# A change to a kernel

A Trainium2 kernel in raw Bass. Each change is traced through the code before it is run; then its result is given, and at the end why.

## The inputs

From the reference program:

~~~python
D_MODEL = 1024
BATCH = 1
SEQ = 512
DEPTH = 2
DEC_BATCH = 1
DEC_SEQ = 32
PAST_LEN = 256
CHUNK = 64
PLE_DIM = 256
EPS = 1e-6
GM_CHUNK = 128
GM_GROUPS = 8
GM_DIM = D_MODEL
GM_GDIM = GM_DIM // GM_GROUPS
SSM_HEADS = 16
SSM_HEAD_DIM = 64
SSM_DIM = SSM_HEADS * SSM_HEAD_DIM
SSM_GROUPS = 2
SSM_STATE = 128
SSM_CONV = 4
SSM_CONV_DIM = SSM_DIM + 2 * SSM_GROUPS * SSM_STATE
RET_HEADS = 8
RET_DK = 128
RET_DV = 256
RET_QK = RET_HEADS * RET_DK
RET_V = RET_HEADS * RET_DV
ROPE_BASE = 10000.0
D_FF = 2816
FFN_CONV = 3
IN0 = 2 * GM_DIM + SSM_DIM + SSM_CONV_DIM + SSM_HEADS
MIX0 = GM_DIM + SSM_DIM
IN1 = 2 * RET_QK + 2 * RET_V
SPLIT0 = (GM_DIM, 2 * GM_DIM, 2 * GM_DIM + SSM_DIM, 2 * GM_DIM + SSM_DIM + SSM_CONV_DIM)
SPLIT1 = (RET_QK, 2 * RET_QK, 2 * RET_QK + RET_V)
kernel_name = 'chunk_causal_gmlp_ssd_retention_convffn_step'
~~~

The reference program's inputs, by name, type and shape:

~~~text
x_prompt: float32 [1, 512, 1024]
x_sample: float32 [1, 32, 1024]
state_ssm_conv: float32 [1, 3, 1536]
state_ssm: float32 [1, 16, 64, 128]
state_ret: float32 [1, 8, 128, 256]
state_ffn_conv: float32 [2, 1, 2, 2816]
p_prompt: float32 [2, 1, 512, 256]
p_sample: float32 [2, 1, 32, 256]
norm_mix: float32 [2, 1024]
norm_ffn: float32 [2, 1024]
norm_ple: float32 [2, 1024]
norm_final: float32 [1024]
l0_w_in: float32 [1024, 4624]
gm_v_gain: float32 [1024]
gm_w_s: float32 [8, 128, 128]
gm_b_s: float32 [8, 128]
ssm_conv_w: float32 [4, 1536]
ssm_conv_b: float32 [1536]
ssm_dt_bias: float32 [16]
ssm_a_log: float32 [16]
ssm_d: float32 [16]
ssm_norm: float32 [1024]
l0_w_out: float32 [2048, 1024]
l1_w_in: float32 [1024, 6144]
ret_norm: float32 [2048]
l1_w_out: float32 [2048, 1024]
ffn_w_gate: float32 [2, 1024, 2816]
ffn_w_up: float32 [2, 1024, 2816]
ffn_conv_w: float32 [2, 3, 2816]
ffn_conv_b: float32 [2, 2816]
ffn_w_down: float32 [2, 2816, 1024]
ple_w_gate: float32 [2, 1024, 1024]
ple_w_proj: float32 [2, 256, 1024]
~~~

## The kernel

This version passes the check below. Parts that the changes do not touch are left out, as marked.

~~~python
import numpy as np
P = 128
TP, TS = 512, 32
T = TP + TS
HALF = 256
D = 1024
KD = D // P
D_FF = 2816
FT = D_FF // P
FFN_PARTS = (8, 8, 6)
GROUPS = 8
SH, SP_, SN = 16, 64, 128
XBC = (SH * SP_ + 2 * 2 * SN) // P
RH, RDK, RDV = 8, 128, 256
PAST = 256
CH = 128
NC = TP // CH
# ... lines 18 to 77 left out
def build(nc, A, O):
# ... lines 79 to 81 left out
    F = mybir.dt.float32
    R = mybir.dt.float32r
# ... lines 84 to 99 left out
    with ctx:
        def sb(name, cols, dt=F):
            return ctx.enter_context(nc.sbuf_tensor(name, [P, cols], dt))
        sems = {}
        def sem(name):
            if name not in sems:
                sems[name] = ctx.enter_context(nc.semaphore(name))
            return sems[name]
        x = sb("x", KD * T)
        op_hi, op_lo = [sb("op0_hi", KD * T, R)], [sb("op0_lo", KD * T, R)]
        early = nc.sbuf_base
# ... lines 111 to 117 stand in the diff
        SLAB = 8 * P
        w_raw = sb("w_raw", RING * SLAB)
        w_hi = sb("w_hi", RING * SLAB, R)
        w_lo = sb("w_lo", RING * SLAB, R)
        vec = sb("vec", NVEC)
        rstd = sb("rstd", T)
        ident = sb("ident", P)
# ... lines 125 to 130 stand in the diff
        ffn_state = sb("ffn_state", 2 * FT * 2)
        ffn_tail = sb("ffn_tail", 2 * FT * 4)
        head_rows = sb("head_rows", 3 * SH)
# ... lines 134 to 143 stand in the diff
            def take(self, n):
                v = arena[:, self.at:self.at + n]
                self.at += n
                assert self.at <= ARENA, self.at
                return v
        V_OVER = GROUPS * VT - KD * T
        bc_tok = arena[:, 0:512]
        NP_ = (NC + 1) * SH
        xbc = arena[:, V_OVER:V_OVER + XBC * T]
# ... lines 153 to 159 stand in the diff
        r = Region(temps)
        xpad = r.take(2 * (T + 6))
        conv = r.take(2 * (T + 3))
        w_spatial, bs_pad = r.take(D), r.take(D)
        dt_t = r.take(T)
        r = Region(temps)
        x_tok, xs, xsd, y_tok, mix = (r.take(n) for n in (D, D, D, D, 2 * 512))
        z_buf = arena[:, temps:temps + 2 * T]
        s_prompt, s_sample = r.take(D), r.take(D)
        (dt_b, da, cs, ecs, dte, etot, p_d) = (r.take(NP_) for _ in range(7))
        ms_v = ssq[:, 0:(NC + 1) * GROUPS]
# ... lines 171 to 182 left out
        dmat = r.take(RH * CH)
        qdec = r.take(RH * CH)
# ... lines 185 to 189 left out
        sc = r.take(NC * CH + TS)
# ... lines 191 to 195 left out
        proj = ctx.enter_context(nc.psum_tensor("proj", [P, 4, 512], F))
        Q = ctx.enter_context(nc.psum_tensor("Q", [P, 4, 512], F))
# ... lines 198 to 201 left out
        consts_in = sem("consts_in")
        stored = sem("stored")
        def part(buf, n, lo, size, pitch=T):
            if isinstance(n, int):
                return buf[:, n * pitch + lo:n * pitch + lo + size]
            return buf[:, ds((n * pitch + lo).v, size)]
# ... lines 208 to 211 left out
        def four(ap):
            return ap.rearrange("p (a b) -> p a b", a=4)
        def out_prompt(g, rows=P):
            q = g.mod(2)
            return proj[0:rows, 2 * q:2 * q + 2, 0:HALF]
        def out_sample(g, rows=P):
# ... lines 218 to 225 left out
        def slab(pe, ph, n, ops, ready=None, k0=0, ks=None):
# ... lines 227 to 231 left out
            for m in range(ph.m):
# ... lines 233 to 235 left out
                for k in ks:
                    if ready:
                        pe.wait_ge(ready[0], ready[1] + k)
                    lo = slot * SLAB + (k * ph.m + m) * P
                    passes = ((w_hi, op_hi[ops]), (w_hi, op_lo[ops]), (w_lo, op_hi[ops]))
                    for j, (w, o) in enumerate(passes):
                        for half in range(2):
                            size = HALF if half == 0 else HALF + TS
                            at = (k0 + k) * T + half * HALF
                            last = nc.tensor.matmul(proj[:, 2 * g.mod(2) + half, 0:size], w[:, lo:lo + P],
                                                    o[:, at:at + size], start=(k == 0 and j == 0),
                                                    stop=(k == ph.kt - 1 and j == 2))
                if ph.kt - 1 in ks:
                    last.then_inc(tile_done, 1)
        def mean_square(pe, name, free=()):
            pe.wait_ge(nsem("ssq"), ncount(name, "ssq", KD))
# ... lines 252 to 256 left out
        def split_high(act, s):
# ... lines 258 to 261 left out
            nc.scalar.activation(w_hi[:, c:c + width], w_raw[:, c:c + width], ACT.Copy).then_inc(w_hi_done, 1)
# ... lines 263 to 277 left out
        def act_root(act, name):
            act.wait_ge(nsem("ms"), ncount(name, "ms", 1))
            nc.scalar.activation(rstd_root[:, 0:HALF], Q[:, 2, 0:HALF], ACT.Sqrt, bias=eps[:, 0:1], scale=1.0 / D)
            nc.scalar.activation(rstd_root[:, HALF:T], Q[:, 3, 0:HALF + TS], ACT.Sqrt, bias=eps[:, 0:1],
                                 scale=1.0 / D).then_inc(nsem("root"), 1)
# ... lines 283 to 286 left out
        def act_operand(act, name, n, src):
            gain, ops = NORM[name]
            nc.scalar.activation(part(op_hi[ops], n, 0, T), src, ACT.Copy, scale=col(gain, n))\
# ... lines 290 to 294 left out
                act.wait_ge(nsem("ssq"), ncount(name, "ssq", n + -1))
            nc.scalar.activation(sq[:, q * T:(q + 1) * T], src, ACT.Square).then_inc(nsem("sq"), 1)
        def dve_operand(dve, name, n, src):
            gain, ops = NORM[name]
            dve.wait_ge(nsem("hi"), ncount(name, "hi", n + 1))
            nc.vector.scalar_tensor_tensor(out=part(op_lo[ops], n, 0, T), in0=src, scalar=col(gain, n),
                                           in1=part(op_hi[ops], n, 0, T), op0=ALU.mult, op1=ALU.subtract)\
                .then_inc(nsem("lo"), 1)
# ... lines 303 to 311 left out
                pool.wait_ge(nsem("ssq"), ncount(name, "ssq", n))
            nc.gpsimd.tensor_tensor(ssq[:, :], ssq[:, :], sq[:, q * T:(q + 1) * T], ALU.add)\
                .then_inc(nsem("ssq"), 1)
# ... lines 315 to 328 left out
        U_FIRST = 4
        WARM = 8
        V_SCALED = {1: (0, 1, 2), 3: (3, 4, 5), 4: (6, 7)}
        SSD_PIECES = ((1, 1, 5, 2, 2),) * NC + ((1, 1, 5, 2, 3),)
        SSD_MIXED = ((), (2,), (3,), (5,), (6,))
# ... lines 334 to 340 stand in the diff
                head("heads_a", At(1, 2, i), 0)
                head("heads_a", At(2, 2, i), 0)
            between()
            for h in (5, 6, 7):
# ... lines 345 to 348 left out
        def _(sp):
            def load(dst, src):
                sp.dma_start(dst, src).then_inc(consts_in, 16)
# ... lines 352 to 375 left out
            first(1)
            load(ones[:, :], A["ones"])
            load(ident[:, :], A["ident"])
            first(2)
# ... lines 380 to 386 stand in the diff
            sp.dma_start(s_sample, A["ssm_state"]).then_inc(sem("s_in_loaded"), 16)
            weights("v", RING)
            weights("u")
            for name in ("xbc", "outa", "z", "outb", "gu00"):
# ... lines 391 to 420 left out
        def _(pool):
            sub, mul = ALU.subtract, ALU.mult
# ... lines 423 to 431 left out
            pool.wait_ge(sem("wdt_hi"), 1)
            nc.gpsimd.tensor_tensor(w_dt_lo[:, :], w_dt[:, :], w_dt_hi[:, :], sub).then_inc(sem("wdt_lo"), 1)
            phase("v")
# ... lines 435 to 440 stand in the diff
                    pool.wait_ge(sem("y_turned"), 2 * p)
                c = NC if p == 0 else p - 1
                three = lambda b, n: b[0:rows, 0:n * SP_].rearrange("p (h q) -> p h q", h=n)
                nc.gpsimd.tensor_tensor(three(y_tok, SH), three(x_tok, SH),
                                        head_rows[0:rows, 2 * SH:3 * SH].unsqueeze(2).broadcast_to([rows, SH, SP_]),
                                        mul).then_inc(sem("y_skip"), 1)
                pool.wait_ge(sem("xs_done"), p + 1)
                if p:
                    pool.wait_ge(sem("st_mm"), 2 * p)
# ... lines 450 to 459 stand in the diff
            phase("outb", lambda n: pool_square(pool, "n_ffn0", n))
            for layer in range(2):
                if layer:
# ... lines 463 to 497 left out
        def _(act):
            def run(dst, src, f, signal=None, **kw):
                ins = nc.scalar.activation(dst, src, f, **kw)
                if signal:
                    ins.then_inc(sem(signal), 1)
                return ins
# ... lines 504 to 519 left out
            for k in range(KD):
                act.wait_ge(sem(f"x_in{k}"), 16)
                run(part(op_hi[0], k, 0, T), part(x, k, 0, T), ACT.Copy, scale=col("mix0", k)).then_inc(nsem("hi"), 1)
# ... lines 523 to 529 left out
            run(w_dt_hi[:, :], w_dt[:, :], ACT.Copy, "wdt_hi")
# ... lines 531 to 549 left out
            def ya_high(g):
                act.wait_ge(sem("gm_ya"), 2 * g + 2)
                run(part(op_hi[1], g, 0, T), ya[:, (g % 2) * T:(g % 2 + 1) * T], ACT.Copy, "gm_hi")
            for n in range(KD):
# ... lines 554 to 558 left out
                if n == 1:
                    act.wait_ge(sem("gm_sum"), GROUPS)
                    run(ms_v, ms_v, ACT.Sqrt, "gm_root", bias=eps[:, 0:1], scale=1.0 / P)
                    act.wait_ge(consts_in, 16 * N_CONSTS)
                    run(a_row[:, :], head_rows[:, SH:2 * SH], ACT.Exp)
                    act.wait_ge(sem("dt_bias"), 1)
# ... lines 565 to 570 stand in the diff
                    run(dte, dte, ACT.Exp)
                    run(etot, etot, ACT.Exp, "decays")
                if n == 5:
                    act.wait_ge(sem("gm_vn"), GROUPS)
                    tok = v_tok[0:TS, :].rearrange("p (g e) -> p g e", g=GROUPS)
                    act.dma_start(O["gm_v"].rearrange("p (g e) -> p g e", g=GROUPS), tok[:, :, TP:VT])\
                        .then_inc(sem("gm_v_out"), 16)
                if n > U_FIRST:
                    ya_high(n - U_FIRST - 1)
            def conv_first(n):
# ... lines 581 to 584 left out
                run(conv[:, q * (T + 3):(q + 1) * (T + 3)], xpad[:, at:at + T + 3], ACT.Identity, "x_tap",
                    bias=col("ssm_b", n), scale=col("ssm_w", n))
            def conv_out(n):
# ... lines 588 to 590 left out
                run(part(conv_tail, n, 0, 6, 6).rearrange("p (a b) -> p a b", a=2), tail[:, :, TS:TS + 3], ACT.Copy,
# ... lines 592 to 595 left out
            late = KD - U_FIRST
            for n in range(XBC):
                split_ahead(act, PH["xbc"], At(n))
                conv_first(n)
                if n <= GROUPS - late:
# ... lines 601 to 605 left out
            def chunk(p, rows):
# ... lines 607 to 611 left out
                run(x_tok[0:rows, 0:512], Q[0:rows, 0, :], ACT.Copy, "x_copied")
                act.wait_ge(sem("x_turned"), 3 * p + 2)
                run(x_tok[0:rows, 512:D], Q[0:rows, 1, :], ACT.Copy, "x_copied")
                act.wait_ge(sem("x_turned"), 3 * p + 3)
                q2 = Q[0:rows, 2, :]
                if rows == CH:
                    run(bc_tok[0:rows, :], q2, ACT.Copy, "x_copied")
                else:
                    run(bc_tok[0:rows, 0:256], q2[:, 0:256], ACT.Copy)
                    run(two(bc_tok[0:rows, 256:512])[:, :, 0:rows], two(q2[:, 256:512])[:, :, 0:rows], ACT.Copy,
# ... lines 622 to 651 left out
            for layer in range(2):
                if layer:
# ... lines 654 to 677 left out
                    def head(name, h, h0):
# ... lines 679 to 683 left out
                        last = not h.k and h.c == RH - 1
# ... lines 685 to 772 left out
        def _(pe):
            def mm(out, w, o, start=True, stop=True):
                return nc.tensor.matmul(out, w, o, start=start, stop=stop)
# ... lines 776 to 786 left out
            def v_turn(g):
                q = g % 2
                pe.wait_ge(sem("v_gelu"), g + 1)
                if g >= 2:
                    pe.wait_ge(sem("gm_sq"), g - 1)
                    pe.wait_ge(sem("v_gained"), g - 1)
# ... lines 793 to 795 left out
                for c in range(NC):
                    nc.tensor.transpose(Q[:, 2 * q, c * CH:(c + 1) * CH], v[:, c * CH:(c + 1) * CH], ident[:, :])
                nc.tensor.transpose(Q[0:TS, 2 * q + 1, 0:P], v[:, TP:T], ident[:, :]).then_inc(sem("v_turned"), 1)
            def first_slab():
                def one_pass(w, o, j, signal):
                    for k in range(KD):
                        if signal:
                            pe.wait_ge(signal, k + 1)
                        for half in range(2):
                            size = HALF if half == 0 else HALF + TS
                            at = k * T + half * HALF
                            last = mm(proj[:, half, 0:size], w[:, k * P:(k + 1) * P], o[:, at:at + size],
                                      start=(k == 0 and j == 0), stop=(k == KD - 1 and j == 2))
                    return last
                pe.wait_ge(sem("warm"), 1)
                for _ in range(WARM):
                    mm(Q[:, 3, 0:HALF], rstd[:, 0:P], rstd[:, 0:HALF])
                pe.wait_ge(w_hi_done, 1)
                one_pass(w_hi, op_hi[0], 0, nsem("hi"))
                one_pass(w_hi, op_lo[0], 1, nsem("lo"))
# ... lines 816 to 818 left out
            for n in range(KD):
# ... lines 820 to 823 left out
                if n == 1:
                    pe.wait_ge(consts_in, 16 * N_CONSTS)
# ... lines 826 to 830 left out
            pe.wait_ge(sem("wdt_lo"), 1)
            qd_ = DT_GROUP % 2
            for k in range(KD):
                for j, (w, o) in enumerate(((w_dt_hi, op_hi[0]), (w_dt_hi, op_lo[0]), (w_dt_lo, op_hi[0]))):
                    for half in range(2):
                        size = HALF + TS * half
                        at = k * T + half * HALF
                        last = mm(proj[0:SH, 2 * qd_ + half, 0:size], w[:, k * SH:(k + 1) * SH], o[:, at:at + size],
                                  start=(k == 0 and j == 0), stop=(k == KD - 1 and j == 2))
            last.then_inc(tile_done, 1)
            def spatial(g):
                pe.wait_ge(sem("gm_vn"), g + 1)
# ... lines 843 to 862 stand in the diff
                    v_turn(KD - 1)
                elif n == 1:
                    pe.wait_ge(tile_read, DT_GROUP + 1)
                    pe.wait_ge(sem("gm_sq"), KD - 1)
                    pe.wait_ge(sem("v_gained"), KD - 1)
                    for c in range(NC + 1):
                        rows = CH if c < NC else TS
                        last = nc.tensor.transpose(Q[0:rows, 0, c * SH:(c + 1) * SH], dt_t[0:SH, c * CH:c * CH + rows],
# ... lines 871 to 880 stand in the diff
                    cs_sums()
            for n in range(XBC):
                slab(pe, PH["xbc"], At(n), 0)
                if KD - U_FIRST + n < GROUPS:
                    spatial(KD - U_FIRST + n)
            slab(pe, PH["outa"], At(0), 1, (sem("gm_lo"), 1))
# ... lines 887 to 891 left out
            def chunk(p, rows):
                c = NC if p == 0 else p - 1
                cols = lambda f: xbc[:, f * T + c * CH:f * T + c * CH + rows]
                state = s_sample if p == 0 else s_prompt
                hc = c * SH
                if p == 0:
                    pe.wait_ge(sem("x_silu"), XBC)
                    pe.wait_ge(sem("gm_ya"), 2 * GROUPS)
                else:
                    pe.wait_ge(sem("y_stored"), 2 * p)
                for half in range(2):
                    for f in range(4):
                        last = nc.tensor.transpose(Q[0:rows, half, f * P:(f + 1) * P], cols(4 * half + f), ident[:, :])
                    last.then_inc(sem("x_turned"), 1)
# ... lines 906 to 909 left out
                for g in range(2):
                    last = mm(Q[0:rows, 2, 256 + g * P:256 + g * P + rows], cols(8 + g), cols(10 + g))
                last.then_inc(sem("x_turned"), 1)
                def rows_of_cs(b):
                    if b == 1:
# ... lines 915 to 926 stand in the diff
                        pe.wait_ge(sem("x_copied"), 3 * p + 2)
                    for j in range(4):
                        h = 4 * b + j
                        m = mix[0:rows, (b % 2) * 512 + j * P:(b % 2) * 512 + j * P + rows]
                        last = mm(Q[0:rows, b // 2, (h % 8) * SP_:(h % 8 + 1) * SP_], m,
                                  xs[0:rows, h * SP_:(h + 1) * SP_])
                    last.then_inc(sem("y_mm"), 1)
# ... lines 934 to 947 left out
                for g in range(2):
                    mm(Q[0:rows, 2 + g, :], cols(10 + g), state[:, g * 512:(g + 1) * 512]).then_inc(sem("y_off"), 1)
                pe.wait_ge(sem("xsd_done"), p + 1)
                for g in range(2):
                    pe.wait_ge(sem("y_scaled"), 2 * p + g + 1)
                    mm(Q[:, 2 + g, :], bc_tok[0:rows, g * P:(g + 1) * P], xsd[0:rows, g * 512:(g + 1) * 512])\
                        .then_inc(sem("st_mm"), 1)
                between(SSD_PIECES[p][3])
                for half in range(2):
                    pe.wait_ge(sem("y_full"), 2 * p + half + 1)
                    for f in range(4):
                        last = nc.tensor.transpose(Q[:, half, f * P:f * P + rows],
                                                   y_tok[0:rows, (4 * half + f) * P:(4 * half + f + 1) * P],
                                                   ident[0:rows, 0:rows])
                    last.then_inc(sem("y_turned"), 1)
                between(SSD_PIECES[p][4])
            for p in range(NC + 1):
                chunk(p, TS if p == 0 else CH)
            assert done[0] == KD * KD
            phase("z", 0)
            phase("outb", 1, (nsem("lo"), ncount("n_yb", "lo", 1)), hook=norm("n_yb"))
            for layer in range(2):
                if layer:
                    def turn1(h):
                        pe.wait_ge(sem("r_kq"), (h * 2 + 2).v)
                        pe.wait_ge(sem("r_mix"), (h * 4 + 1).v)
                        for c in range(NC):
                            t = slice(c * CH, (c + 1) * CH)
                            last = mm(Q[:, 0, t], k_t[:, t], q_t[:, t])
                        last.then_inc(sem("r_scores"), 1)
                        mm(Q[0:TS, 1, 0:TS], k_t[:, TP:T], q_t[:, TP:T])
                        nc.tensor.transpose(Q[0:TS, 1, P:2 * P], k_t[:, TP:T], ident[:, :])
                        for c in range(NC):
                            t = slice(c * CH, (c + 1) * CH)
                            last = nc.tensor.transpose(Q[:, 2, t], k_t[:, t], ident[:, :])
                        last.then_inc(sem("r_kturn"), 1)
                    def turn2(h):
# ... lines 985 to 989 left out
                        for e in range(2):
                            last = nc.tensor.transpose(Q[0:TS, 1, e * P:(e + 1) * P], v_t[:, e * T + TP:(e + 1) * T],
                                                       ident[:, :])
                        last.then_inc(sem("r_vturn"), 1)
                    def turn3(h):
# ... lines 995 to 1000 left out
                        mm(Q[:, 1, 0:RDV], k_tok[0:TS, NC * RDK:], rv_tok[0:TS, NC * RDV:]).then_inc(sem("r_kv"), 1)
                    def turn4(h):
# ... lines 1003 to 1010 left out
                        mm(out, qd[:, TP:T], s_in, start=False).then_inc(sem("r_y"), 1)
                    def turn5(h):
# ... lines 1013 to 1017 left out
                        for e in range(2):
                            at = NC * RDV + e * P
                            last = nc.tensor.transpose(Q[:, 1, e * TS:(e + 1) * TS], yn[0:TS, at:at + P],
                                                       ident[0:TS, 0:TS])
                        last.then_inc(sem("r_yturn"), 1)
                    turns = (turn1, turn2, turn3, turn4, turn5)
                    def head(name, h, h0):
                        n = (h + -h0) * 6
                        first = not h.k and h.c == 0
                        last = not h.k and h.c == RH - 1
                        for r_ in range(6):
# ... lines 1029 to 1036 left out
                            slab(pe, PH[name], n + r_, 1, (nsem("lo"), ncount("n_mix1", "lo", 1)) if first and r_ == 0 else None)
# ... lines 1038 to 1056 left out
                for part_, nt in enumerate(FFN_PARTS):
                    if part_ == 0:
                        phase(f"gu{layer}0", 1 - HID[layer], (nsem("lo"), ncount(LAYER[layer], "lo", 1)), hook=norm(LAYER[layer]))
# ... lines 1060 to 1066 left out
                phase(f"gate{layer}", 1 - HID[layer], (nsem("lo"), ncount(PLE[layer], "lo", 1)))
            mean_square(pe, "n_out")
        def retention_dve(dve, scaled, add_to_x, group):
            add, sub, mul = ALU.add, ALU.subtract, ALU.mult
            tt = nc.vector.tensor_tensor
            stt = nc.vector.scalar_tensor_tensor
# ... lines 1073 to 1078 left out
            def turn1(h):
                over = lambda b: b.unsqueeze(1).broadcast_to([P, NC, CH])
                dve.wait_ge(sem("r_scores"), (h + 1).v)
                tt(four(sc[:, 0:TP]), four(Q[:, 0, :]), over(table(dmat, h)), mul).then_inc(sem("r_scd"), 1)
                tt(four(qd[:, 0:TP]), four(q_t[:, 0:TP]), over(table(qdec, h)), mul).then_inc(sem("r_scd"), 1)
# ... lines 1084 to 1103 left out
            def turn4(h):
# ... lines 1105 to 1121 left out
                for c in range(NC + 1):
                    rows = CH if c < NC else TS
                    nc.vector.tensor_scalar(yn[0:rows, c * RDV:(c + 1) * RDV], y(c), mv[0:rows, 2 * c:2 * c + 1],
                                            sd[0:rows, c:c + 1], sub, mul).then_inc(sem("r_norm"), 1)
# ... lines 1126 to 1147 left out
            def head(name, h, h0):
# ... lines 1149 to 1152 left out
                last = not h.k and h.c == RH - 1
# ... lines 1154 to 1174 left out
            def last(n):
# ... lines 1176 to 1179 left out
        def _(dve):
            add, sub, mul = ALU.add, ALU.subtract, ALU.mult
            tt = nc.vector.tensor_tensor
            stt = nc.vector.scalar_tensor_tensor
# ... lines 1184 to 1214 left out
                    dve.wait_ge(nsem("ssq"), k)
                tt(ssq[:, :], ssq[:, :], sq[:, q * T:(q + 1) * T], add).then_inc(nsem("ssq"), 1)
# ... lines 1217 to 1223 left out
            def v_gain(g):
# ... lines 1225 to 1230 left out
                tt(four(v_tok[:, at:at + TP]), four(Q[:, 2 * q, :]), gain.unsqueeze(1).broadcast_to([P, NC, P]), mul)
                tt(v_tok[0:TS, at + TP:at + VT], Q[0:TS, 2 * q + 1, 0:P], gain[0:TS, :], mul)\
                    .then_inc(sem("v_gained"), 1)
            def v_sum(g):
                q = g % 2
                c0 = g * (NC + 1)
                nc.vector.tensor_reduce(ms_v[:, c0:c0 + NC], four(v_sq[:, q * VT:q * VT + TP]), AX.X, add)
# ... lines 1238 to 1245 left out
            scaled(At(DT_GROUP), lambda c, w: dt_t[0:SH, c:c + w], rows=SH)
            steps = [0]
            def link(ins):
                steps[0] += 1
                ins.then_inc(sem("dt_steps"), 1)
                dve.wait_ge(sem("dt_steps"), steps[0])
            n_ = NC * SH
            by_head = lambda b: b.rearrange("p (c h) -> p c h", h=SH)
            spread = lambda row: row.unsqueeze(1).broadcast_to([P, NC + 1, SH])
            def dt_bias():
                link(nc.vector.memset(dt_b, 0.0))
                dve.wait_ge(sem("dt_turned"), 1)
                dve.wait_ge(consts_in, 16 * N_CONSTS)
                nc.vector.tensor_copy(dt_b[:, 0:n_], Q[:, 0, 0:n_])
                link(nc.vector.tensor_copy(dt_b[0:TS, n_:], Q[0:TS, 0, n_:NP_]))
                tt(by_head(dt_b), by_head(dt_b), spread(head_rows[:, 0:SH]), add).then_inc(sem("dt_bias"), 1)
            def dt_softplus():
                dve.wait_ge(sem("dt_exp"), 1)
                link(nc.vector.tensor_scalar(p_c, p_b, 2.0, None, add))
                link(nc.vector.reciprocal(p_c, p_c))
                link(tt(p_c, p_c, p_b, mul))
                link(tt(p_d, p_c, p_c, mul))
                link(nc.vector.tensor_scalar(p_a, p_d, 1.0 / 17, 1.0 / 15, mul, add))
                for k in (13, 11, 9, 7, 5, 3):
                    link(tt(p_a, p_a, p_d, mul))
                    link(nc.vector.tensor_scalar(p_a, p_a, 1.0 / k, None, add))
                link(tt(p_a, p_a, p_d, mul))
                link(stt(out=p_a, in0=p_a, scalar=1.0, in1=p_c, op0=add, op1=mul))
# ... lines 1274 to 1279 stand in the diff
                dve.wait_ge(sem("cs_mm"), 1)
# ... lines 1281 to 1286 stand in the diff
                v = four(v_tok[:, at:at + TP])
                tt(v, v, ms_v[:, c0:c0 + NC].unsqueeze(2).broadcast_to([P, NC, P]), mul)
                v = v_tok[0:TS, at + TP:at + VT]
                nc.vector.tensor_scalar(v, v, ms_v[0:TS, c0 + NC:c0 + NC + 1], None, mul).then_inc(sem("gm_vn"), 1)
            def ya_out(g):
                dve.wait_ge(sem("gm_s"), g + 1)
                dve.wait_ge(sem("u_gelu"), g + 1)
                if g >= 2:
                    dve.wait_ge(sem("gm_lo"), g - 1)
# ... lines 1296 to 1299 left out
            def ya_low(g):
                dve.wait_ge(sem("gm_hi"), g + 1)
                tt(part(op_lo[1], g, 0, T), ya[:, (g % 2) * T:(g % 2 + 1) * T], part(op_hi[1], g, 0, T), sub)\
                    .then_inc(sem("gm_lo"), 1)
            for n in range(KD):
                scaled(group("u", n), lambda c, w: part(u_g, n, c, w))
                if n == 0:
                    v_gain(KD - 2)
                    v_sum(KD - 2)
                    dve.wait_ge(sem("gm_in"), 32)
                    nc.vector.memset(w_spatial.rearrange("p (g i) -> p g i", g=GROUPS)[64:128, :, 0:64], 0.0)\
# ... lines 1311 to 1314 left out
                    dt_bias()
                    dve.wait_ge(sem("gm_root"), 1)
                    nc.vector.reciprocal(ms_v, ms_v).then_inc(sem("gm_rms"), 1)
                    dve.wait_ge(sem("gm_rms"), 1)
# ... lines 1319 to 1324 stand in the diff
                    ya_out(n - U_FIRST)
                if n == U_FIRST:
                    dt_sums()
                if n == U_FIRST + 1:
                    dve.wait_ge(sem("gm_v_out"), 16)
                if n > U_FIRST:
                    ya_low(n - U_FIRST - 1)
            for q in range(2):
                nc.vector.memset(xpad[:, q * (T + 6):q * (T + 6) + 3], 0.0)
            late = KD - U_FIRST
            for n in range(XBC):
# ... lines 1336 to 1343 left out
                if late + n < GROUPS:
# ... lines 1345 to 1348 left out
                for tap in range(1, 4):
                    dve.wait_ge(sem("x_steps"), n * 5 + 1 + tap)
                    stt(out=acc, in0=xpad[:, at + tap:at + tap + T + 3], scalar=col("ssm_w", n + tap * XBC), in1=acc,
                        op0=mul, op1=add).then_inc(sem("x_steps"), 1)
                if late + n <= GROUPS:
# ... lines 1354 to 1357 left out
            def chunk(p, rows):
# ... lines 1359 to 1361 left out
                per_head = lambda b, h0, nh, rows: b[0:rows, c * SH + h0:c * SH + h0 + nh].unsqueeze(2)\
                    .broadcast_to([rows, nh, SP_])
# ... lines 1364 to 1366 left out
                tt(heads3(xs), heads3(x_tok), per_head(dt_b, 0, SH, rows), mul).then_inc(sem("xs_done"), 1)
                def segments(b):
                    dve.wait_ge(sem("cs_rows"), 4 * p + b + 1)
                    if b >= 2:
                        dve.wait_ge(sem("y_mm"), 4 * p + b - 1)
                    elif p:
                        dve.wait_ge(sem("y_mm"), 4 * p - 1 + b)
# ... lines 1374 to 1380 stand in the diff
                    dve.wait_ge(sem("decayed"), 4 * p + b + 1)
                    dve.wait_ge(sem("x_copied"), 3 * p + 3)
                    m = four(mix[0:rows, (b % 2) * 512:(b % 2 + 1) * 512])[:, :, 0:rows]
                    cb = bc_tok[0:rows, 256 + (b // 2) * P:256 + (b // 2) * P + rows]
                    tt(m, m, cb.unsqueeze(1).broadcast_to([rows, 4, rows]), mul).then_inc(sem("mixed"), 1)
# ... lines 1386 to 1398 left out
                for g in range(2):
                    half = slice(g * 512, (g + 1) * 512)
# ... lines 1401 to 1403 left out
                for g in range(2):
                    half = slice(g * 512, (g + 1) * 512)
# ... lines 1406 to 1412 left out
                for g in range(2):
                    dve.wait_ge(sem("st_mm"), 2 * p + g + 1)
                    dve.wait_ge(sem("s_new"), 4 * p + g + 1)
                    half = slice(g * 512, (g + 1) * 512)
# ... lines 1417 to 1419 left out
            for p in range(NC + 1):
                chunk(p, TS if p == 0 else CH)
# ... lines 1422 to 1521 left out
def kernel(**inputs):
# ... lines 1523 to 1536 left out
    arrays = {}
# ... lines 1538 to 1540 left out
    arrays["w_xbc"] = slabs(w0[:, 3 * D:3 * D + XBC * P], 8)
    arrays["w_dt"] = w0[:, 3 * D + XBC * P:].reshape(KD, P, SH).transpose(1, 0, 2).reshape(P, -1)
    arrays["w_outa"], arrays["w_outb"] = slabs(a["l0_w_out"][0:D], 8), slabs(a["l0_w_out"][D:], 8)
    q, k, v, g = (slabs(w, 8) for w in (w1[:, 0:D], w1[:, D:2 * D], w1[:, 2 * D:4 * D], w1[:, 4 * D:6 * D]))
    heads = np.concatenate([k.reshape(RH, 1, P, -1), q.reshape(RH, 1, P, -1), v.reshape(RH, 2, P, -1),
                            g.reshape(RH, 2, P, -1)], 1)
    arrays["w_heads_a"], arrays["w_heads_b"] = heads[0:5].reshape(30, P, -1), heads[5:8].reshape(18, P, -1)
    arrays["w_ret_a"], arrays["w_ret_b"] = slabs(a["l1_w_out"][0:D], 8), slabs(a["l1_w_out"][D:], 8)
    for layer in range(2):
        off = 0
        for part, nt in enumerate(FFN_PARTS):
            cols = slice(off * P, (off + nt) * P)
            both = np.stack([slabs(a["ffn_w_gate"][layer][:, cols], 8), slabs(a["ffn_w_up"][layer][:, cols], 8)], 1)
            arrays[f"w_gu{layer}{part}"] = both.reshape(2 * nt, P, -1)
            arrays[f"w_down{layer}{part}"] = slabs(a["ffn_w_down"][layer][cols], nt)
            off += nt
        arrays[f"w_pp{layer}"] = slabs(a["ple_w_proj"][layer], 2, 2)
        arrays[f"w_gate{layer}"] = slabs(a["ple_w_gate"][layer], 8)
    f32 = np.float32
    t = np.arange(CH)
    lg = np.log(1.0 - 2.0 ** (-5.0 - np.arange(RH)))
    diff = t[None, :] - t[:, None]
    dmat = np.where(diff[None] >= 0, np.exp(lg[:, None, None] * np.maximum(diff, 0)[None]), 0.0)
    arrays["dmat"] = dmat.transpose(1, 0, 2).reshape(P, -1).astype(f32)
    qdec = np.exp(lg[:, None] * (t + 1.0)).reshape(1, -1)
    arrays["qdec"] = np.broadcast_to(qdec, (P, RH * CH)).astype(f32)
    pos = np.concatenate([np.arange(TP), PAST + np.arange(TS)]).astype(f32)
    inv = f32(10000.0) ** (-np.arange(RDK // 2, dtype=f32) / f32(RDK // 2))
    ang = inv[:, None] * pos[None, :]
    cos, sin = np.cos(ang), np.sin(ang)
    cos, sin = np.concatenate([cos, cos]), np.concatenate([-sin, sin])
    scale = f32(RDK) ** f32(-0.5)
    arrays["cos_q"], arrays["sin_q"] = cos.astype(f32), sin.astype(f32)
    arrays["cos_k"], arrays["sin_k"] = (cos * scale).astype(f32), (sin * scale).astype(f32)
    arrays["ident"] = np.eye(P, dtype=f32)
    arrays["ones"] = np.ones((P, P), f32)
    arrays["tri"] = (t[:, None] <= t[None, :]).astype(f32)
    arrays["neg"] = np.where(t[:, None] <= t[None, :], 0.0, -3e38).astype(f32)
    kdec = np.exp(lg[None, :] * (CH - 1.0 - t)[:, None])
    kdec_s = np.exp(lg[None, :] * (TS - 1.0 - np.minimum(t, TS - 1))[:, None])
    g_chunk = np.broadcast_to(np.exp(lg * CH), (P, RH))
    g_sample = np.broadcast_to(np.exp(lg * TS), (P, RH))
    arrays["vec"] = np.concatenate(
# ... lines 1584 to 1587 left out
        + [m.astype(f32) for m in (kdec, kdec_s, g_chunk, g_sample)], 1)
    arrays["x"] = tokens(a["x_prompt"][0], a["x_sample"][0])
    arrays["p"] = np.concatenate([tokens(a["p_prompt"][i, 0], a["p_sample"][i, 0]) for i in range(2)], 1)
    rows = np.concatenate([a["ssm_dt_bias"], a["ssm_a_log"], a["ssm_d"]])
    arrays["head_rows"] = np.broadcast_to(rows[None], (P, 3 * SH))
    arrays["conv_state"] = a["state_ssm_conv"][0].reshape(3, XBC, P).transpose(2, 1, 0).reshape(P, -1)
# ... lines 1594 to 1600 stand in the diff
    outs = {"y": (P, KD * T), "conv_tail": (P, XBC * 6), "ssm_prompt": (P, D), "ssm_sample": (P, D),
            "ret_prompt": (RH, RDK, RDV), "ret_sample": (RH, RDK, RDV), "ffn_tail": (P, 2 * FT * 4), "gm_v": (TS, D)}
    nc = bacc.Bacc("TRN2", target_bir_lowering=False, num_devices=1)
    A = {n: nc.dram_tensor("in_" + n, v.shape, mybir.dt.float32, kind="ExternalInput").ap() for n, v in arrays.items()}
    O = {n: nc.dram_tensor("out_" + n, s, mybir.dt.float32, kind="ExternalOutput").ap() for n, s in outs.items()}
    build(nc, A, O)
    r = run_bass_kernel_spmd(nc, [{"in_" + n: v for n, v in arrays.items()}], core_ids=[0]).results[0]
    o = {n: r["out_" + n] for n in outs}
    y = o["y"].reshape(P, KD, T).transpose(2, 1, 0).reshape(T, D)
    tail = o["conv_tail"].reshape(P, XBC, 2, 3).transpose(2, 3, 1, 0).reshape(2, 1, 3, XBC * P)
    ssm = [o[n].T.reshape(1, SH, SP_, SN) for n in ("ssm_prompt", "ssm_sample")]
    ffn = o["ffn_tail"].reshape(P, 2, FT, 2, 2).transpose(3, 1, 4, 2, 0).reshape(2, 2, 1, 2, D_FF)
    c = np.ascontiguousarray
    return (c(y[None, 0:TP]), c(y[None, TP:]), c(tail[0]), c(tail[1]), c(ssm[0]), c(ssm[1]),
            c(o["ret_prompt"][None]), c(o["ret_sample"][None]), c(ffn[0]), c(ffn[1]), c(o["gm_v"][None]))
~~~

## The check

Each version is built for the chip and then run in the instruction-level simulator with its race detector on. The run must end, and the outputs must be finite and agree with the reference within bounds. A version can fail by a data race, a semaphore race, a deadlock, NaN or inf, wrong values, a read of memory that it has not written, or a refusal by the build. The simulator fills memory that was never written with NaN and refuses most reads of bytes that still belong to an earlier tile.

## Change 1, to the kernel above

~~~diff
--- before.py
+++ after.py
@@ -111,7 +111,9 @@
         op_hi.append(sb("op1_hi", KD * T, R))
         op_lo.append(sb("op1_lo", KD * T, R))
         ARENA = 15200
+        arena_at = nc.sbuf_base
         arena = sb("arena", ARENA)
+        ssq_at = nc.sbuf_base
         ssq = sb("ssq", T)
         u_g = nc.alloc_sbuf_tensor_at("u_g", [P, KD * T], F, offset=early)
         v_tok = nc.alloc_sbuf_tensor_at("v_tok", [P, GROUPS * VT], F, offset=early + 4 * KD * T)
@@ -125,6 +127,7 @@
         ones = sb("ones", P)
         tri = sb("tri", P)
         neg = sb("neg", P)
+        sq_at = nc.sbuf_base
         sq = sb("sq", 2 * T)
         eps = sb("eps", 1)
         token = sb("token", 2)
@@ -134,10 +137,16 @@
         a_row = sb("a_row", SH)
         conv_state = sb("conv_state", XBC * 3)
         conv_tail = sb("conv_tail", XBC * 6)
+        w_dt_at = nc.sbuf_base
         w_dt = sb("w_dt", 8 * SH)
         w_dt_hi = sb("w_dt_hi", 8 * SH, R)
         w_dt_lo = sb("w_dt_lo", 8 * SH, R)
+        pick = sb("pick", 8)
+        pick_r = sb("pick_r", 4, R)
         rstd_root = sq[:, 0:T]
+        cs_t = nc.alloc_sbuf_tensor_at("cs_t", [P, T], R, offset=ssq_at)
+        cs_b = nc.alloc_sbuf_tensor_at("cs_b", [P, 2 * 512], R, offset=sq_at)
+        ones_r = nc.alloc_sbuf_tensor_at("ones_r", [P, P], R, offset=w_dt_at)
         class Region:
             def __init__(self, at=0):
                 self.at = at
@@ -153,7 +162,9 @@
         r = Region(V_OVER)
         v_buf = r.take(2 * T)
         v_sq = r.take(2 * VT)
+        bias_r = nc.alloc_sbuf_tensor_at("bias_r", [P, D], R, offset=arena_at + 4 * r.at)
         gain_rows = r.take(D)
+        da_3 = arena[:, r.at:r.at + 3 * NP_]
         p_a, p_b, p_c = (r.take(NP_) for _ in range(3))
         assert r.at <= V_OVER + XBC * T
         temps = V_OVER + XBC * T
@@ -334,7 +345,8 @@
         SSD_END = ((1,), (), (4,), (), (7,))
         LAYER = ("n_ffn0", "n_ffn1")
         PLE = ("n_ple0", "n_ple1")
-        N_CONSTS = 7
+        N_CONSTS = 8
+        HL = 3 * SH
         def heads(eng, head, between, drain=None):
             head("heads_a", At(0), 0)
             with eng.Fori(0, 2) as i:
@@ -380,7 +392,7 @@
             first(3)
             sp.dma_start(gain_rows, A["gain_rows"]).then_inc(sem("gain_in"), 16)
             for dst, name in ((tri, "tri"), (neg, "neg"), (head_rows, "head_rows"), (conv_state, "conv_state"),
-                              (ffn_state, "ffn_state")):
+                              (ffn_state, "ffn_state"), (pick, "pick")):
                 load(dst[:, :], A[name])
             for dst, name in ((w_spatial, "w_spatial"), (bs_pad, "bs_pad")):
                 sp.dma_start(dst, A[name]).then_inc(sem("gm_in"), 16)
@@ -435,6 +447,18 @@
             phase("u")
             phase("xbc")
             low_ahead(pool, PH["outa"], At(0))
+            def by_block(p, rows):
+                c = NC if p == 0 else p - 1
+                if p >= 2:
+                    pool.wait_ge(sem("cs_rows"), 4 * (p - 1))
+                out = cs_b[0:HL, (p % 2) * 512:(p % 2) * 512 + 4 * rows].rearrange("p (j t) -> p j t", j=4)
+                nc.gpsimd.tensor_tensor(out, cs_t[0:HL, c * CH:c * CH + rows].unsqueeze(1).broadcast_to([HL, 4, rows]),
+                                        pick[0:HL, 0:4].unsqueeze(2).broadcast_to([HL, 4, rows]), mul)\
+                    .then_inc(sem("by_block"), 1)
+            pool.wait_ge(sem("cs_split"), 1)
+            pool.wait_ge(consts_in, 16 * N_CONSTS)
+            pool.wait_ge(sem("gm_lo"), GROUPS)
+            by_block(0, TS)
             def chunk(p, rows):
                 pool.wait_ge(sem("x_copied"), 3 * p + 3)
                 if p:
@@ -450,10 +474,13 @@
                 nc.gpsimd.tensor_tensor(three(xsd, SH), three(xs, SH),
                                         dte[0:rows, c * SH:(c + 1) * SH].unsqueeze(2).broadcast_to([rows, SH, SP_]),
                                         mul).then_inc(sem("xsd_done"), 1)
+                if p < NC:
+                    by_block(p + 1, CH)
             for p in range(NC + 1):
                 chunk(p, TS if p == 0 else CH)
                 for n in SSD_MIXED[p] + SSD_END[p]:
                     low_ahead(pool, PH["outa"], At(n))
+            pool.wait_ge(sem("by_block"), NC + 1)
             pool_squares(pool, "n_yb", "n_in")
             phase("z", lambda n: pool_square(pool, "n_yb", n))
             pool_squares(pool, "n_ffn0", "n_yb")
@@ -565,6 +592,19 @@
                     run(p_a, dt_b, ACT.Abs, "dt_abs")
                     act.wait_ge(sem("dt_abs"), 1)
                     run(p_b, p_a, ACT.Exp, "dt_exp", scale=-1.0)
+                if n == 2:
+                    act.wait_ge(sem("gm_in"), 32)
+                    act.wait_ge(sem("v_gained"), GROUPS)
+                    run(bias_r[0:64, :], bs_pad[0:64, :], ACT.Copy, "bias_hi")
+                    act.wait_ge(sem("wdt_lo"), 1)
+                    run(ones_r[0:64, :], ones[0:64, :], ACT.Copy, "ones_set")
+                    run(pick_r[0:HL, :], pick[0:HL, 4:8], ACT.Copy, "ones_set")
+                if n == U_FIRST:
+                    act.wait_ge(sem("cs_mm"), 1)
+                    act.wait_ge(sem("gm_vn"), GROUPS)
+                    run(cs_t[0:HL, 0:TP], Q[0:HL, 3, :], ACT.Copy, "cs_hi")
+                    act.wait_ge(sem("cs_copied"), 1)
+                    run(cs_t[0:HL, TP:T], Q[0:HL, 2, 256:256 + TS], ACT.Copy, "cs_hi")
                 if n == 5:
                     act.wait_ge(sem("cs_copied"), 1)
                     run(ecs, cs, ACT.Exp)
@@ -843,20 +883,25 @@
                 if g >= 2:
                     pe.wait_ge(sem("gm_ya"), 2 * g - 2)
                 q = 2 * (g % 2)
-                bias = bs_pad[:, g * P:(g + 1) * P]
+                bias = bias_r[0:64, g * P:(g + 1) * P]
+                mm(Q[:, q, :], ones_r[0:64, :], bias.unsqueeze(1).broadcast_to([64, NC, P]), stop=False)
                 for c in range(NC):
                     at = g * VT + c * P
-                    mm(Q[:, q, c * CH:(c + 1) * CH], ones[:, :], bias, stop=False)
                     mm(Q[:, q, c * CH:(c + 1) * CH], v_tok[:, at:at + P], w_spatial[:, g * P:(g + 1) * P], start=False,
-                       stop=True)
-                mm(Q[:, q + 1, 0:TS], ones[:, :], bias[:, 0:TS], stop=False)
+                       stop=(c == NC - 1))
+                mm(Q[:, q + 1, 0:TS], ones_r[0:64, :], bias[:, 0:TS], stop=False)
                 mm(Q[:, q + 1, 0:TS], v_tok[:, g * VT + TP:(g + 1) * VT], w_spatial[:, g * P:g * P + TS],
                    start=False).then_inc(sem("gm_s"), 1)
             def cs_sums():
                 pe.wait_ge(sem("da_done"), 1)
                 mm(Q[:, 2, 0:NP_], tri[:, :], da)
                 mm(Q[:, 2, 128:128 + NC * SH], ones[:, :], da[:, 0:NC * SH])
-                mm(Q[:, 2, 128 + NC * SH:128 + NP_], ones[0:TS, :], da[0:TS, NC * SH:NP_]).then_inc(sem("cs_mm"), 1)
+                mm(Q[:, 2, 128 + NC * SH:128 + NP_], ones[0:TS, :], da[0:TS, NC * SH:NP_])
+                for c in range(NC + 1):
+                    rows = CH if c < NC else TS
+                    out = Q[0:HL, 3, c * CH:(c + 1) * CH] if c < NC else Q[0:HL, 2, 256:256 + TS]
+                    last = mm(out, da_3[0:rows, c * HL:(c + 1) * HL], tri[0:rows, 0:rows])
+                last.then_inc(sem("cs_mm"), 1)
             for n in range(KD):
                 slab(pe, PH["u"], At(n), 0)
                 if n == 0:
@@ -871,10 +916,12 @@
                                                    ident[0:SH, 0:SH])
                     last.then_inc(sem("dt_turned"), 1)
                 if n == U_FIRST:
+                    pe.wait_ge(sem("bias_lo"), 1)
+                    pe.wait_ge(sem("ones_set"), 2)
                     pe.wait_ge(sem("gm_mask"), 1)
                     pe.wait_ge(sem("v_padded"), 2)
                 if n == U_FIRST + 1:
-                    pe.wait_ge(sem("cs_copied"), 1)
+                    pe.wait_ge(sem("cs_split"), 1)
                 if n >= U_FIRST:
                     spatial(n - U_FIRST)
                 if n == U_FIRST:
@@ -915,12 +962,11 @@
                         pe.wait_ge(sem("x_copied"), 3 * p + 3)
                     elif b >= 2:
                         pe.wait_ge(sem("seg_done"), 16 * p + 4 * (b - 1))
-                    bank = 3 - b % 2
-                    for j in range(4):
-                        h = hc + 4 * b + j
-                        last = mm(Q[0:rows, bank, j * P:j * P + rows], da[0:rows, h:h + 1].broadcast_to([rows, rows]),
-                                  tri[0:rows, 0:rows])
-                    last.then_inc(sem("cs_rows"), 1)
+                    if b == 0:
+                        pe.wait_ge(sem("by_block"), p + 1)
+                    at = (p % 2) * 512
+                    mm(Q[0:rows, 3 - b % 2, 0:4 * rows], pick_r[0:HL, b:b + 1].broadcast_to([HL, rows]),
+                       cs_b[0:HL, at:at + 4 * rows]).then_inc(sem("cs_rows"), 1)
                 def diagonal(b):
                     pe.wait_ge(sem("mixed"), 4 * p + b + 1)
                     if b == 0:
@@ -1274,6 +1320,8 @@
                 link(nc.vector.tensor_scalar(dt_b, dt_b, 0.0, None, ALU.max))
                 link(stt(out=dt_b, in0=p_a, scalar=2.0, in1=dt_b, op0=mul, op1=add))
                 link(stt(out=by_head(da), in0=by_head(dt_b), scalar=-1.0, in1=spread(a_row[:, :]), op0=mul, op1=mul))
+                link(nc.vector.tensor_copy(da_3.rearrange("p (c r h) -> p c r h", r=3, h=SH),
+                                           by_head(da).unsqueeze(2).broadcast_to([P, NC + 1, 3, SH])))
                 nc.vector.memset(da[32:64, n_:], 0.0)
                 nc.vector.memset(da[64:128, n_:], 0.0).then_inc(sem("da_done"), 1)
             def dt_sums():
@@ -1281,6 +1329,11 @@
                 link(nc.vector.tensor_copy(cs, Q[:, 2, 0:NP_]))
                 nc.vector.tensor_copy(etot, Q[:, 2, 128:128 + NP_])
                 tt(dte, Q[:, 2, 128:128 + NP_], cs, sub).then_inc(sem("cs_copied"), 1)
+                lo = slice(2 * SH, HL)
+                dve.wait_ge(sem("cs_hi"), 1)
+                tt(cs_t[lo, 0:TP], Q[lo, 3, :], cs_t[lo, 0:TP], sub)
+                dve.wait_ge(sem("cs_hi"), 2)
+                tt(cs_t[lo, TP:T], Q[lo, 2, 256:256 + TS], cs_t[lo, TP:T], sub).then_inc(sem("cs_split"), 1)
             def v_scale(g):
                 at, c0 = g * VT, g * (NC + 1)
                 dve.wait_ge(sem("v_gained"), g + 1)
@@ -1319,6 +1372,8 @@
                 elif n == 2:
                     dt_softplus()
                     nc.vector.memset(s_prompt, 0.0).then_inc(sem("s_zero"), 1)
+                    dve.wait_ge(sem("bias_hi"), 1)
+                    tt(bias_r[32:64, :], bs_pad[32:64, :], bias_r[32:64, :], sub).then_inc(sem("bias_lo"), 1)
                 for g in V_SCALED.get(n, ()):
                     v_scale(g)
                 if n >= U_FIRST:
@@ -1374,7 +1429,7 @@
                     for j in range(4):
                         h = c * SH + 4 * b + j
                         at = (b % 2) * 512 + j * P
-                        stt(out=mix[0:rows, at:at + rows], in0=Q[0:rows, 3 - b % 2, j * P:j * P + rows],
+                        stt(out=mix[0:rows, at:at + rows], in0=Q[0:rows, 3 - b % 2, j * rows:(j + 1) * rows],
                             scalar=cs[0:rows, h:h + 1], in1=neg[0:rows, 0:rows], op0=sub, op1=ALU.min)\
                             .then_inc(sem("seg_done"), 1)
                 def mixed(b):
@@ -1594,7 +1649,11 @@
     arrays["ffn_state"] = a["state_ffn_conv"][:, 0].reshape(2, 2, FT, P).transpose(3, 0, 2, 1).reshape(P, -1)
     arrays["gain_rows"] = np.broadcast_to(a["gm_v_gain"][None], (P, D))
     arrays["w_spatial"] = a["gm_w_s"].transpose(2, 0, 1).reshape(P, -1)
-    arrays["bs_pad"] = np.concatenate([a["gm_b_s"].reshape(1, -1), np.zeros((P - 1, D), f32)])
+    arrays["bs_pad"] = np.zeros((P, D), f32)
+    arrays["bs_pad"][0] = arrays["bs_pad"][32] = a["gm_b_s"].reshape(-1)
+    row, four = np.arange(P)[:, None], np.arange(4)[None, :]
+    used = (row < SH) | ((row >= 2 * SH) & (row < 3 * SH))
+    arrays["pick"] = np.concatenate([used & (row % 4 == four), used & (row % SH // 4 == four)], 1).astype(f32)
     arrays["ssm_state"] = a["state_ssm"][0].reshape(SH * SP_, SN).T
     arrays["ret_state"] = a["state_ret"][0]
     arrays = {n: np.ascontiguousarray(v) for n, v in arrays.items()}
~~~

### Trace

1. The hunks in order.
 - Allocation: `cs_t` (R, 544 columns) sits over `ssq`, `cs_b` (R, 1024) over `sq` (1088), `ones_r` (R, 128) over `w_dt` (128). `pick` (8) and `pick_r` (4) are new.
 - Arena: `bias_r` lies over `gain_rows`, `da_3` (240 columns) over `p_a, p_b, p_c`.
 - `N_CONSTS` becomes 8, `HL` is 48, and SP loads `pick`.
 - Pool: `by_block` fills `cs_b`, semaphore `by_block`.
 - ACT: `bias_hi`, `ones_set`, `cs_hi`.
 - PE: the bias becomes one matmul per bank, `cs_sums` adds products in banks 3 and 2, and `rows_of_cs` becomes one matmul.
 - DVE: the `da_3` copy, `cs_split`, `bias_lo`, and a new pitch `j * rows`.
 - Host: `bs_pad` rows 0 and 32, and `pick`.

2. Values of the new rows. `da_3` holds three copies of the 16 heads per chunk, so `da_3.T @ tri` gives cs at rows 0-15, 16-31 and 32-47. ACT writes the rounded value to all 48. DVE turns rows 32-47 into the residue (`lo = slice(2 * SH, HL)`). `pick[:, 0:4]` keeps `row % 4 == j`, and columns 4-7 keep `row % 16 // 4 == b`, with rows 16-31 zeroed by `used`. For b=2, j=1 the survivors are rows 9 and 41: high plus low of head 9. For b=3, j=3 they are rows 15 and 47. The output column is `j*rows + t`, which is what DVE now reads: for TS, 4*32=128 columns, for CH, 512, one bank. Rows 16-31 are written by ACT, so zero times finite leaves no NaN.

3. Bias values. Rows 0 and 32 of `bs_pad` hold b, the rest zero. `bias_r[0:64]` is rounded, and DVE subtracts on 32:64, leaving the residue in row 32. Ones over 64 rows sum to high plus low. In `spatial` the first matmul starts over all 512 columns of bank q, so its bits are set there. The four products use `start=False` and add. By the Trainium skill's PSUM page, a later matmul without first_mm accumulates where the bit is set; `stop` has no effect on hardware. The correct sum results.

4. Is `gain_rows` dead when `bias_r` is written? ACT waits `v_gained >= GROUPS`, incremented by the last gain op of each group, and the reading ops precede it in DVE order. At the far end, `bias_r` covers xbc offsets 2368 to 3392 (v_buf 1088 plus v_sq 1280), thus tiles 4 to 6. `spatial(7)` runs in the xbc loop at n=3, ahead of slab 4 on PE, and matmuls complete in order. Tile 4 cannot be finished, read and convolved before that `tile_done`.

5. `da_3` over `p_a..p_c`: the last reader of `p_a` is the `stt` into `dt_b`, and `link` waits after it and after `da`. ACT's use of `p_a`/`p_b` ended with `dt_exp`. `da_done` follows the copy. It meets xbc tile 6 only, which comes after `cs_sums`. The sample product uses only rows 0:32, so the padding rows do not matter.

6. `ones_r` over `w_dt`: `w_dt` is read by ACT for `w_dt_hi` and by Pool for `w_dt_lo`; ACT waits `wdt_lo` first. PE then reads `w_dt_hi` and `w_dt_lo`, separate buffers. With conv_tail 288 bytes the recorded base lands on, or just below, `w_dt`; 512 bytes do not reach beyond it. PE waits `ones_set` 2 and `bias_lo` 1 at n=4, before `spatial(0)`.

7. `cs_t` over `ssq`: `ms_v` is its first 40 columns. Could ACT overwrite it while `v_scale` reads? ACT waits `gm_vn >= GROUPS`; DVE scales groups 6 and 7 at n=4 before `dt_sums`. The next write of `ssq` is `pool_squares`, preceded by `pool.wait_ge(sem("by_block"), NC + 1)`, so all `cs_t` reads are complete.

8. Bank conflicts in the split. After `cs_mm`, ACT reads bank 3 while DVE reads bank 2. ACT waits `cs_copied` before bank 2. DVE waits `cs_hi` 1 before bank 3 (ACT has finished there), then `cs_hi` 2 before bank 2. PE's next writer of banks 2 and 3 is `spatial(1)` at n=5, after `cs_split`, a stronger wait than the removed `cs_copied`. Before `cs_sums`, bank 3 was read for group 7; DVE passes `gm_root`, which follows `gm_sum` of all groups and so every square, before `da_done`.

9. Deadlock at n=4? PE: slab, `spatial(0)`, `cs_sums`. DVE: `v_scale(6,7)`, `ya_out(0)` needing `gm_s` 1, then `dt_sums`. ACT: `cs_mm`, `gm_vn`, `cs_copied`. None of PE's steps needs ACT's n=4 copies. At n=2, DVE waits `bias_hi`; ACT reaches it after `dt_exp`, needing `gm_in` 32 (two DMAs) and `v_gained` 8, neither of which awaits DVE past that point. The leading ACT lines of that loop are left out.

10. `cs_b` slots. Slot p%2; `by_block(2)` waits `cs_rows` 4, `by_block(4)` waits 12, exactly the end of chunk p-2. Inside Pool chunk p the wait is for 4p, already implied by `y_turned` 2p. PE waits `by_block >= p+1` at b=0. The first write into `sq` follows `cs_split` and `gm_lo` 8, which also covers `ya`, wherever it lies. The next ACT write to `sq` follows ACT's last chunk work, behind `seg_done` and therefore behind the last `cs_rows`.

11. Constants: ones, ident and the five earlier loads make 7, plus `pick` 8. ACT copies `pick` after its n=1 wait on all; Pool waits itself. Bank reuse in `rows_of_cs` keeps the `x_copied` and `seg_done` waits. Partition starts are 0 or 32 throughout; DVE's two-SBUF-input op `bias_r[32:64]` has both inputs in quadrant 1.

12. Operand forms: the two operands of each R matmul are R on both sides. Pool reads R and writes R as it does for `w_dt_lo`. The step-0 stationary operand replaces a step-0 moving-window form of `da`. Whether the builder accepts a 2-D output against the 3-D `[64, NC, P]` moving operand cannot be seen; element counts agree at 512.

13. Space: the new bytes are `pick` 32 and `pick_r` 16 per partition, plus any padding. RING and NVEC are left out, so the total cannot be formed.

14. Weighing: no race, deadlock, or unwritten read is found. The riskiest new access is `cs_t` over `ssq`, closed by ACT's `gm_vn` wait and Pool's `by_block` wait. The remaining doubt is a build refusal over the operand shape or space. The forecast is a pass.

Verdict before the run: it passes the check (chance of passing: 77 in 100).

### Result

The version passed the check. It also gave the right result on a Trainium2 chip.

## Why change 1 passed

A near version failed with a data race:

~~~text
RaceCondition: Single-core race (core 0)
WRITE(cs_t_51) without proper synchronization with prior op READ(ssq) which is DVE instruction #130, but this WRITE is only synchronized with DVE instructions through #128.
Prior Instruction I-13808 : DVE TensorScalarPtr out=[dt.float32@v_tok_50_set+4352:[[5120, 32], [1, 128]]] in=[dt.float32@v_tok_50_set+4352:[[5120, 32], [1, 128]], dt.float32@ssq_set+34:[[544, 32], [1, 1]]] op0=AluOpType.mult reverse0=False op1=AluOpType.bypass reverse1=False apply_transpose=False is_tensor_scalar_addr=False is_scalar_tensor_tensor=False is_tensor_tensor_scan=False negate_second_output=False  update:S[gm_vn]++1
[cut]
~~~

From that version to this one:

~~~diff
--- before.py
+++ after.py
@@ -602,4 +602,5 @@
                 if n == U_FIRST:
                     act.wait_ge(sem("cs_mm"), 1)
+                    act.wait_ge(sem("gm_vn"), GROUPS)
                     run(cs_t[0:HL, 0:TP], Q[0:HL, 3, :], ACT.Copy, "cs_hi")
                     act.wait_ge(sem("cs_copied"), 1)
~~~

`cs_t` is placed with `offset=ssq_at`, so it shares bytes with `ms_v`, the first 40 columns of `ssq`. DVE reads those columns in `v_scale`, and `V_SCALED` leaves groups 6 and 7 to n == 4, the iteration in which ACT writes `cs_t`.

The wait on `cs_mm` does not cover those reads. PE reaches `cs_sums` after `da_done`, signalled at n == 2, and `spatial(0)` asks only for `gm_vn` 1. `act.wait_ge(sem("gm_vn"), GROUPS)` closes the gap, because the last read of each group carries one `gm_vn` increment.

The near version lacks exactly that line. Its message names the write of `cs_t_51` against DVE instruction #130, a TensorScalarPtr that reads `ssq_set+34` and updates `gm_vn`. Column 34 is `c0 + NC` for g = 6, that is 6*5+4, so this is the sample read of group 6. The write was synchronized with DVE only through #128.

The rule, from the message and the code, is that a write under another name to the same bytes must be ordered after the last read of the old name. At the other end, Pool's `pool.wait_ge(sem("by_block"), NC + 1)` stands before `pool_squares`. This version ran correctly on the chip; the near version on the chip is not run.

The trace in hindsight. The forecast was right. Step 7 decided it: it named the `v_scale` reads of `ms_v`, groups 6 and 7 at n=4, and the `gm_vn` wait that the near version lacks.

Step 12 is false in "replaces a step-0 moving-window form of `da`": in the removed `mm`, the broadcast `da` was the second argument, the stationary operand, and `tri` was the moving one. The conclusion is unharmed.

The pass settles the doubts of steps 12 and 13: the builder takes the 2-D output with the 3-D moving operand, and the space suffices. Step 6 guessed at the padding below `w_dt`. Steps 7 and 10 rest partly on left-out ACT, Pool and square code, and step 8 on left-out `v_turn` readers.

To carry over. When a change lays a new buffer over an old one at a fixed offset, find the last read of the old bytes on every other engine and check that the new writer waits, directly or through other engines' waits, for a semaphore incremented by that read or, where it is a compute read and not a DMA's, by a later compute instruction or drain of its engine, since a wait on another producer may cover only earlier instructions.
